# A change to a kernel

A Trainium2 kernel in Tile. Each change is traced through the code before it is run; then its result is given, and at the end why.

## The inputs

From the reference program:

~~~python
D_MODEL = 2048
BATCH = 1
SEQ = 256
DEPTH = 1
GRID_W = 64
CTX_LEN = 256
HEAD_DIM = 128
N_Q_HEADS = 16
N_KV_HEADS = 4
Q_PER_KV = N_Q_HEADS // N_KV_HEADS
WINDOW = 128
BLOCK = 128
ROPE_THETA = 10000.0
GLA_HEADS = 4
GLA_DK = D_MODEL // 2 // GLA_HEADS
GLA_DV = D_MODEL // GLA_HEADS
GLA_LOWRANK = 16
GLA_GATE_NORM = 16.0
GLA_CHUNK = 64
D_FF = 5632
CONV_W = 3
EPS = 1e-6
ATTN_WIDTH = N_Q_HEADS * HEAD_DIM
KV_WIDTH = N_KV_HEADS * HEAD_DIM
GLA_K_WIDTH = GLA_HEADS * GLA_DK
GLA_V_WIDTH = GLA_HEADS * GLA_DV
IN_SPLITS = (ATTN_WIDTH, KV_WIDTH, KV_WIDTH, GLA_K_WIDTH, GLA_K_WIDTH, GLA_V_WIDTH, GLA_V_WIDTH,
             GLA_LOWRANK, GLA_LOWRANK, D_MODEL, D_MODEL)
IN_WIDTH = sum(IN_SPLITS)
kernel_name = "hybrid_swa_gla_convffn_prefix_dit"
_drawn_inputs = setup_inputs
def setup_inputs(seed: int = 0) -> dict:
    key = jax.random.key(seed)
    ks = jax.random.split(key, 24)
    D, L = D_MODEL, DEPTH
    def nrm(k, shape, s):
        return jax.random.normal(k, shape, jnp.float32) * s
    return {
        "x": nrm(ks[0], (BATCH, SEQ, D), 1.0),
        "c": nrm(ks[1], (BATCH, D), 1.0),
        "ctx": nrm(ks[2], (BATCH, CTX_LEN, D), 1.0),
        "c_ctx": nrm(ks[3], (D,), 1.0),
        "w_mod": nrm(ks[4], (L, D, 6 * D), 0.5 * D ** -0.5),
        "b_mod": nrm(ks[5], (L, 6 * D), 0.02),
        "g_mix": 1.0 + nrm(ks[6], (L, D), 0.05),
        "w_in": nrm(ks[7], (L, D, IN_WIDTH), D ** -0.5),
        "q_norm": 1.0 + nrm(ks[8], (L, HEAD_DIM), 0.05),
        "k_norm": 1.0 + nrm(ks[9], (L, HEAD_DIM), 0.05),
        "attn_sink": nrm(ks[10], (L, N_Q_HEADS), 0.5),
        "w_gate_f": nrm(ks[11], (L, GLA_LOWRANK, GLA_K_WIDTH), GLA_LOWRANK ** -0.5),
        "b_gate_f": nrm(ks[12], (L, GLA_K_WIDTH), 0.1),
        "w_gate_b": nrm(ks[13], (L, GLA_LOWRANK, GLA_K_WIDTH), GLA_LOWRANK ** -0.5),
        "b_gate_b": nrm(ks[14], (L, GLA_K_WIDTH), 0.1),
        "gla_norm": 1.0 + nrm(ks[15], (L, GLA_DV), 0.05),
        "w_attn_o": nrm(ks[16], (L, ATTN_WIDTH, D), ATTN_WIDTH ** -0.5),
        "w_gla_o": nrm(ks[17], (L, GLA_V_WIDTH, D), GLA_V_WIDTH ** -0.5),
        "w_out": nrm(ks[18], (L, D, D), D ** -0.5),
        "g_ffn": 1.0 + nrm(ks[19], (L, D), 0.05),
        "w_up": nrm(ks[20], (L, D, 2 * D_FF), D ** -0.5),
        "conv_w": nrm(ks[21], (L, CONV_W, 2 * D_FF), CONV_W ** -0.5),
        "conv_b": nrm(ks[22], (L, 2 * D_FF), 0.02),
        "w_down": nrm(ks[23], (L, D_FF, D), D_FF ** -0.5),
    }
def setup_inputs(seed=0):
    import zlib
    import numpy as np
    out = dict(_drawn_inputs(seed))
    spreads = {}
    factors = {'b_mod': 2.771,
     'g_mix': 4.929,
     'q_norm': 8.0,
     'k_norm': 8.0,
     'attn_sink': 8.0,
     'w_gate_f': 3.885,
     'b_gate_f': 8.0,
     'w_gate_b': 4.315,
     'b_gate_b': 8.0,
     'gla_norm': 8.0,
     'g_ffn': 3.663,
     'conv_b': 8.0}
    for name, (base, spread) in spreads.items():
        noise = np.random.default_rng([zlib.crc32(name.encode()), seed]).standard_normal(out[name].shape)
        drawn = base * np.exp(spread * noise) if base else spread * noise
        out[name] = __import__('jax').numpy.asarray(drawn.astype(out[name].dtype))
    for name, factor in factors.items():
        out[name] = (out[name] * factor).astype(out[name].dtype)
    return out
~~~

## The kernel

This version passes the check below. Parts that the changes do not touch are left out, as marked.

~~~python
from contextlib import ExitStack
import numpy as np
import concourse.bass as bass
import concourse.tile as tile
from concourse import mybir
F32 = mybir.dt.float32
F32R = mybir.dt.float32r
U8 = mybir.dt.uint8
AF = mybir.ActivationFunctionType
ALU = mybir.AluOpType
AX = mybir.AxisListType
PSUM = bass.MemoryType.PSUM
P = 128
D = 2048
T = 256
KT = D // P
HD = 128
GRID_W = 64
EPS = 1e-6
NEG = -3.0e38
QA, KA, VA, QB, KB, VB, RB = 0, 2048, 2560, 3072, 4096, 5120, 7168
LR, GA, GB = 9216, 9248, 11296
DFF = 5632
SCALE = HD ** -0.5
def layer_kernel(ctx, tc, A, out):
    nc = tc.nc
    V, S, G, PE = nc.vector, nc.scalar, nc.gpsimd, nc.tensor
    pool = lambda *a, **k: ctx.enter_context(tc.tile_pool(*a, **k))
    cst = pool(name="cst", bufs=1)
    big = pool(name="big", bufs=16)
    wr = pool(name="wr", bufs=7)
    wh = pool(name="wh", bufs=3)
    f2 = pool(name="f2", bufs=1)
    sm = pool(name="sm", bufs=4)
    dram = pool(name="dram", bufs=1, space=bass.MemoryType.DRAM)
    acc = pool(name="acc", bufs=4, space=PSUM)
    ps = pool(name="ps", bufs=1, space=PSUM)
    w_in = A["w_in"][0]
    w_mod = A["w_mod"][0]
    F2_BUFS = {"fa": 4, "fb": 4, "fc": 6}
    def M(name, shape, dt=F32):
        return big.tile(shape, dt, name=name, tag="M")
    def W2(tag, name, shape, dt=F32):
        return f2.tile(shape, dt, name=name, tag=tag, bufs=F2_BUFS[tag])
    def bank(name, shape=(P, 512), side=False):
        return ps.tile(list(shape), F32, name=name, tag="side" if side else "main", bufs=3 if side else 1)
    def split(hi, lo, src):
        S.activation(hi, src, AF.Copy)
        return V.tensor_tensor(lo, src, hi.bitcast(F32), op=ALU.subtract).ins
    def in_order(*ins):
        for a, b in zip(ins, ins[1:]):
            tc.add_manual_dep(b, a.name, mybir.DependencyInfo(
                mybir.DependencyClass.NoSync, mybir.DependencyReason.DATA), reason="order")
    last, pin = [None], [None]
    opening = []
    def pe_seq(i):
        if opening and opening[0] is not i.ins:
            in_order(opening[0], i.ins)
            opening[:] = [i.ins]
        return i
    def mm(*a, **k):
        r = pe_seq(PE.matmul(*a, **k))
        last[0] = r.ins
        return r
    def after(i):
        if pin[0] is not None:
            tc.add_manual_dep(i.ins, pin[0].name, mybir.DependencyInfo(
                mybir.DependencyClass.NoSync, mybir.DependencyReason.DATA), reason="place among the products")
        return i
    def mm_b(*a, **k):
        return pe_seq(after(PE.matmul(*a, **k)))
    def turn_b(*a):
        return pe_seq(after(PE.transpose(*a)))
    chain = [None]
    def load(dst, src):
        d = nc.sync.dma_start(dst, src).ins
        if chain and chain[-1] is None:
            chain[:] = [d]
        elif chain:
            tc.add_manual_dep(d, chain[-1].name, mybir.DependencyInfo(
                mybir.DependencyClass.NoSync, mybir.DependencyReason.DATA), reason="order of loads")
            chain[:] = [d]
        return d
    ident = cst.tile([P, P], F32, name="ident")
    load(ident, A["k_ident"])
    x00 = M("x00", [P, D])
    load(x00, A["x"][0][0:P, :])
    crow = sm.tile([32, P], F32, name="crow", tag="t128", bufs=2)
    nc.scalar.dma_start(crow[0:16, :], A["c"][0].rearrange("(k p) -> k p", p=P))
    nc.scalar.dma_start(crow[16:32, :], A["c_ctx"].rearrange("(k p) -> k p", p=P))
    sel = cst.tile([P, 34], F32, name="sel")
    G.dma_start(sel, A["k_sel"])
    ones = cst.tile([P, P], F32, name="ones")
    V.memset(ones, 1.0)
    silu_c = S.activation(crow, crow, AF.Silu)
    with tc.issue_after(silu_c.ins):
        S.preload_act_table_set("natural_log_exp_and_others")
    cS = W2("fb", "cS", [P, KT, 32])
    V.memset(cS, 0.0)
    csd = dram.tile([KT, P], F32, name="csd")
    G.dma_start(csd, crow[0:16, :])
    pt = bank("pc0", (P, 32))
    PE.transpose(pt, crow, ident[:32, :32])
    for i in range(2):
        V.tensor_copy(cS[:, :, i], pt[:, 16 * i:16 * i + 16])
    def columns(name, parts, eng=G, put=None):
        rows = sm.tile([P, P], F32, name="rows", tag="t128", bufs=2)
        n = 0
        for ap in parts:
            k = ap.shape[0] // P
            eng.dma_start(rows[n:n + k, :], ap.rearrange("(k p) -> k p", p=P))
            n += k
        t = cst.tile([P, n], F32, name=name)
        def turn():
            pt = bank("pt_" + name, (P, P))
            turn_b(pt[:, :n], rows[:n, :], ident[:n, :n])
            V.tensor_copy(t, pt[:, :n])
        if put is None:
            turn()
        else:
            put(turn)
        return t
    turn_c1 = []
    c1 = columns("c1", [A["b_mod"][0], A["g_mix"][0], A["g_ffn"][0]], put=turn_c1.append)
    bmod, gmix, gffn = c1[:, 0:96], c1[:, 96:112], c1[:, 112:128]
    bg_steps = []
# ... lines 127 to 129 left out
    def defer(n, fn):
        later.append([n, fn])
    def flush():
        while later:
            later.pop(0)[1]()
    def aside():
        if beside:
            beside[2] += beside[1]
            while beside[2] >= 1.0:
                beside[2] -= 1.0
                next(beside[0], None)
    def midway():
        if beside:
            pin[0] = last[0]
            aside()
            pin[0] = None
    def tick():
# ... lines 147 to 154 left out
        bg_rate[1] += bg_rate[0]
        while bg_rate[1] >= 1.0 and bg_steps:
            bg_rate[1] -= 1.0
            bg_steps.pop(0)()
        pin[0] = None
    def wload(src):
        n = src.shape[0] // P
        raw = wr.tile([P, 2, 512], F32, name="raw", tag="raw")
        load(raw[:, 0:n, :], src.rearrange("(c p) d -> p c d", p=P))
        return raw
    hold, last_lo = [], [None]
    early, hold_hi = [], []
    def wsplit(src):
        if early and isinstance(early[0], tuple):
            return early.pop(0)
        return wsplit_raw(early.pop(0) if early else wload(src), src.shape[0] // P)
    def wsplit_raw(raw, n=2):
        with tc.high_priority():
            hi = wh.tile([P, 2, 512], F32R, name="whi", tag="whi")
            lo = wh.tile([P, 2, 512], F32R, name="wlo", tag="wlo")
            j = S.activation(hi[:, 0:n, :], raw[:, 0:n, :], AF.Copy).ins
            i = V.tensor_tensor(lo[:, 0:n, :], raw[:, 0:n, :], hi[:, 0:n, :].bitcast(F32), op=ALU.subtract).ins
            before = hold.pop(0) if hold else None
            if before is not None:
                in_order(before, i)
            before = hold_hi.pop(0) if hold_hi else None
            if before is not None:
                in_order(before, j)
            last_lo[0] = i
        return hi, lo
    def proj_nat(w, r0, c0, kts, lhs, evac, by_tile=False, mid=None):
        banks = [acc.tile([P, 512], F32, name="acc", tag="acc") for _ in lhs]
        mms = []
        for k0 in kts[::2]:
            tick()
            nk = min(2, kts[-1] + 1 - k0)
            hi, lo = wsplit(w[r0 + k0 * P:r0 + (k0 + nk) * P, c0:c0 + 512])
            def part0(i):
                for k in range(nk):
                    kt = k0 + k
                    ahi, alo = lhs[i](kt)
                    mm(banks[i], ahi, hi[:, k, :], start=(kt == kts[0]), stop=False)
                    mms.append(mm(banks[i], alo, hi[:, k, :], start=False, stop=False).ins)
            def part1(i):
                for k in range(nk):
                    kt = k0 + k
                    mms.append(mm(banks[i], lhs[i](kt)[0], lo[:, k, :], start=False,
                                         stop=(kt == kts[-1])).ins)
            if by_tile and k0 + nk > kts[-1]:
                for i in range(len(lhs)):
                    part0(i)
                    part1(i)
                    if i:
                        in_order(end, mms[-4])
                    end = mms[-1]
            else:
                for part in (part0, part1):
                    for i in range(len(lhs)):
                        part(i)
                    if part is part0:
                        (mid or midway)()
        for i in range(len(lhs)):
            evac(i, banks[i])
    def proj_T(w, c0, kts, rhs, evac, mid=None):
        n = len(rhs)
        per = 2 // n
        banks = [acc.tile([P, 512], F32, name="acc", tag="acc") for _ in range(4 // per)]
        for k0 in kts[::2]:
            tick()
            nk = min(2, kts[-1] + 1 - k0)
            hi, lo = wsplit(w[k0 * P:(k0 + nk) * P, c0:c0 + 512])
            for part in range(2):
                if part:
                    (mid or midway)()
                for f in range(4):
                    for k in range(nk):
                        kt = k0 + k
                        w_ = (lo if part else hi)[:, k, f * P:(f + 1) * P]
                        for i, r in enumerate(rhs):
                            b = (f % per) if n == 1 else i
                            o = banks[f // per][:, b * T:(b + 1) * T]
                            ahi, alo = r(kt)
                            mm(o, w_, ahi, start=(kt == kts[0] and b == 0 and part == 0),
                                      stop=(kt == kts[-1] and part == 1), skip_group_check=True)
                            if part == 0:
                                mm(o, w_, alo, start=False, stop=False, skip_group_check=True)
        for i in range(len(banks)):
            evac(i, banks[i])
    def proj_pair(w, c0, kts, pair, banks, evac):
        for k0 in kts[::2]:
            tick()
            nk = min(2, kts[-1] + 1 - k0)
            hi, lo = wsplit(w[k0 * P:(k0 + nk) * P, c0:c0 + 512])
            for f in range(4):
                for k in range(nk):
                    mm(banks[f], hi[:, k, f * P:(f + 1) * P], pair(k0 + k),
                                  start=(k0 + k == kts[0]), stop=False, skip_group_check=True)
            for f in range(4):
                for k in range(nk):
                    mm(banks[f][:, 0:T], lo[:, k, f * P:(f + 1) * P], pair(k0 + k)[:, 0, :],
                              start=False, stop=(k0 + k == kts[-1]), skip_group_check=True)
        for f in range(4):
            evac(f, banks[f])
    ALL = list(range(KT))
    def mod_both(part, t0, n, dst, put=None):
        a = []
        c0, w = part * D + t0 * P, n * P
        nk = 16 // n
        def step(k0):
            if k0 == 0:
                a.append(bank(f"pm{part}_{t0}", (P, w), side=True))
            raw = M("mraw", [P, nk, w])
            load(raw, w_mod[k0 * P:(k0 + nk) * P, c0:c0 + w].rearrange("(c p) d -> p c d", p=P))
            for k in range(nk):
                kt = k0 + k
                q = 32 * (kt % 4)
                mm_b(a[0][q:q + 32, :], cS[:, kt, :], raw[:, k, :], start=(kt < 4), stop=(kt >= 12))
            if k0 == KT - nk:
                tr = W2("fb", "mtr", [P, n, 4, 32])
                V.transpose(tr.rearrange("p a b c -> p (a b c)"), a[0])
                a.append(tr)
                if put is not None:
                    put(end)
        def end():
            pc = bank(f"pcol{part}_{t0}", (32, n * 4, 2))
            mm_b(pc, sel[:, 0:32], a[1].rearrange("p a b c -> p (a b) c")[:, :, 0:2], start=True, stop=True)
            pv = pc.rearrange("p (a b) c -> p b c a", b=4)
            for b4 in range(4):
                V.tensor_copy(dst[32 * b4:32 * b4 + 32, :, t0:t0 + n], pv[:, b4, :, :])
            b0 = part * 16 + t0
            d = dst[:, :, t0:t0 + n]
            V.tensor_tensor(d, d, bmod[:, b0:b0 + n].unsqueeze(1).to_broadcast([P, 2, n]), op=ALU.add)
        steps = [lambda k0=k0: step(k0) for k0 in range(0, KT, nk)]
        return steps if put is not None else steps + [end]
    def mod_latent(parts, begin=None):
        seq = [(part, dst, h, j) for h in range(2) for part, dst in parts for j in range(KT)]
        raws, row = {}, []
        def get(i):
            if 0 <= i < len(seq) and i not in raws:
                part, _, h, j = seq[i]
                raws[i] = wr.tile([P, 2, 512], F32, name="raw", tag="raw").rearrange("p a b -> p (a b)")
                load(raws[i], A["w_modT"][part - 2, h, j])
        def half(h):
            row[:] = [f2.tile([P, 1024], F32, name="csrow", tag="mod", bufs=1)]
            load(row[0], csd[8 * h:8 * h + 8, :].rearrange("k p -> (k p)").partition_broadcast(P))
        def step(i):
            part, dst, h, j = seq[i]
            get(i)
            get(i + 1)
            d = dst[:, j:j + 1]
            b0 = part * 16 + j
            i0 = V.tensor_tensor_reduce(out=raws[i], in0=raws[i], in1=row[0], scale=1.0,
                                        scalar=d if h else bmod[:, b0:b0 + 1],
                                        op0=ALU.mult, op1=ALU.add, accum_out=d).ins
            if begin is not None and i == 0:
                in_order(begin, i0)
            in_order(last_lo[0], i0)
        n = len(seq) // 2
        idle_ = lambda: None
        return ([lambda: half(0), idle_] + [lambda i=i: step(i) for i in range(n)]
                + [lambda: half(1), idle_] + [lambda i=i: step(i) for i in range(n, 2 * n)])
    def rows_from_cols(name, col):
        pt = bank("pt_" + name, (KT, P), side=True)
        turn_b(pt, col, ident)
        row = sm.tile([KT, P], F32, name="row", tag="t128", bufs=2)
        S.activation(row, pt, AF.Copy)
        d = dram.tile([KT, P], F32, name="d" + name)
        G.dma_start(d, row)
        r = M(name, [P, D])
        G.dma_start(r, d.rearrange("k p -> (k p)").partition_broadcast(P))
        return r
    shift1 = cst.tile([P, 2, KT], F32, name="shift1")
    scale1 = cst.tile([P, 2, KT], F32, name="scale1")
    shift2 = cst.tile([P, KT], F32, name="shift2")
    scale2 = cst.tile([P, KT], F32, name="scale2")
    gcol1 = cst.tile([P, KT], F32, name="gcol1")
    gcol2 = cst.tile([P, KT], F32, name="gcol2")
    def rms_scale(ss, n, shape):
        v = sm.tile(shape, F32, name="msq", tag="msq")
        r = sm.tile(shape, F32, name="rstd", tag="rstd")
        t = sm.tile(shape, F32, name="newt", tag="newt")
        V.tensor_scalar(v, ss, 1.0 / n, EPS, op0=ALU.mult, op1=ALU.add)
        S.activation(r, v, AF.Ln)
        S.activation(r, r, AF.Exp, scale=-0.5)
        V.tensor_tensor(t, r, r, op=ALU.mult)
        V.tensor_tensor(t, t, v, op=ALU.mult)
        V.tensor_scalar(t, t, -0.5, 1.5, op0=ALU.mult, op1=ALU.add)
        V.tensor_tensor(r, r, t, op=ALU.mult)
        return r
    groups = [(0, 2), (2, 2), (4, 4), (8, 4), (12, 4)]
    mods = [[mod_both(part, t0, n, dst, put) for part, dst in ((1, scale1), (0, shift1))]
            for (t0, n), put in zip(groups, [None, None] + 3 * [lambda fn: defer(0, fn)])]
    xr = [M(f"xr{i}", [P, 8, T]) for i in range(4)]
    rrow1 = []
    kbt = M("kb0", [P, 4, 512])
    vb0 = M("vb0", [P, 4, 512])
    def load_tokens(s):
        x = []
        for t in range(2):
            x_ = x00
            if s or t:
                x_ = M(f"x{s}{t}", [P, D])
                load(x_, A["ctx" if s else "x"][0][t * P:(t + 1) * P, :])
            x.append(x_)
        return x
    def square(eng, x_, t, ss):
        junk = (kbt, vb0)[t].rearrange("p a b -> p (a b)")
        if eng is S:
            return S.activation(junk, x_, AF.Square, accum_out=ss[:, t:t + 1]).ins
        return V.scalar_tensor_tensor(junk, x_, 1.0, x_, op0=ALU.mult, op1=ALU.mult,
                                      accum_out=ss[:, t:t + 1]).ins
    def turn_tokens(s, t, x_):
        for g in range(4):
            pt = bank("ptx", (P, 4, P), side=True)
            for k in range(4):
                kt = g * 4 + k
                i = PE.transpose(pt[:, k, :], x_[:, kt * P:(kt + 1) * P], ident)
                if not s + t + kt:
                    opening[:] = [i.ins]
                pe_seq(i)
            dst = xr[2 * s + g // 2][:, (g % 2) * 4:(g % 2) * 4 + 4, t * P:(t + 1) * P]
            if g % 2:
                i = V.tensor_copy(dst, pt).ins
            else:
                S.activation(dst, pt, AF.Copy)
        return i
    def factors(ss):
        cols = rms_scale(ss, D, [P, 2])
        dgs = [sm.tile([P, P], F32, name="dg", tag="t128", bufs=2) for _ in range(2)]
        for t in range(2):
            V.tensor_scalar(dgs[t], ident, cols[:, t:t + 1], None, op0=ALU.mult)
        return dgs
    def factor_row(s, dgs):
        pr = bank("pr", (P, T), side=True)
        for t in range(2):
            pe_seq(PE.matmul(pr[:, t * P:(t + 1) * P], ones[:, 0:P], dgs[t], start=True, stop=True))
        r = W2("fa", f"rrow{s}", [P, T])
        S.activation(r, pr, AF.Copy)
        rrow1.append(r)
    def h_tok(s, t):
        return lambda kt: (hh[s][kt // 8][:, kt % 8, t * P:(t + 1) * P],
                           hl[s][kt // 8][:, kt % 8, t * P:(t + 1) * P])
    def h_all(s):
        return lambda kt: (hh[s][kt // 8][:, kt % 8, :], hl[s][kt // 8][:, kt % 8, :])
    h_x = [h_tok(0, 0), h_tok(0, 1)]
    h_xc = h_x + [h_tok(1, 0), h_tok(1, 1)]
    def affine_split(hi, lo, xk, row, scale, shift):
        a = V.scalar_tensor_tensor(xk, xk, scale, row, op0=ALU.mult, op1=ALU.mult)
        S.activation(hi, xk, AF.Identity, bias=shift)
        b = V.scalar_tensor_tensor(lo, xk, shift, hi.bitcast(F32), op0=ALU.add, op1=ALU.subtract)
        return a.ins, b.ins
    def affine_scale(s, t0, n):
        sc = scale1[:, s, t0:t0 + n]
        V.scalar_tensor_tensor(sc, sc, 1.0, gmix[:, t0:t0 + n], op0=ALU.add, op1=ALU.mult)
        for kt in range(t0, t0 + n):
            xk = xr[2 * s + kt // 8][:, kt % 8, :]
            V.scalar_tensor_tensor(xk, xk, scale1[:, s, kt:kt + 1], rrow1[s], op0=ALU.mult, op1=ALU.mult)
    def affine_shift(s, t0, n):
        for kt in range(t0, t0 + n):
            xk = xr[2 * s + kt // 8][:, kt % 8, :]
            sh = shift1[:, s, kt:kt + 1]
            hi, lo = hh[s][kt // 8][:, kt % 8, :], hl[s][kt // 8][:, kt % 8, :]
            j = S.activation(hi, xk, AF.Identity, bias=sh).ins
            i = V.scalar_tensor_tensor(lo, xk, sh, hi.bitcast(F32), op0=ALU.add, op1=ALU.subtract).ins
        return i, j
    def add_to(dst, first):
        def evac(i, b):
            if first:
                S.activation(dst(i), b, AF.Copy)
            else:
                V.tensor_tensor(dst(i), dst(i), b, op=ALU.add)
        return evac
    hh, hl = [[], []], [[], []]
    def more_h(half):
        for s in range(2):
            hh[s].append(M(f"h{s}{half}hi", [P, 8, T], F32R))
            hl[s].append(M(f"h{s}{half}lo", [P, 8, T], F32R))
    warm = acc.tile([P, 512], F32, name="warm", tag="acc")
    def idle(n):
        for _ in range(n):
            pe_seq(PE.transpose(warm[:, 0:P], ident, ident))
    x_t = load_tokens(0)
    sums = [sm.tile([P, 2], F32, name="ss0", tag="ss0", bufs=2) for _ in range(2)]
    square(S, x_t[0], 0, sums[0])
    i = turn_tokens(0, 0, x_t[0])
    in_order(i, square(V, x_t[1], 1, sums[0]))
    turn_tokens(0, 1, x_t[1])
    turn_c1[0]()
    (a0, a1, ea), (b0, b1, eb) = mods[0]
    a0()
    dgs = factors(sums[0])
    a1()
    factor_row(0, dgs)
    idle(8)
    ea()
    b0()
    affine_scale(0, *groups[0])
    idle(12)
    b1()
    idle(6)
    eb()
    idle(14)
    more_h(0)
    qb0 = [W2("fc", "qb0", [P, 512]) for _ in range(4)]
    kts = ALL[0:2]
    early.extend(wload(w_in[0:2 * P, QB + j * 512:QB + j * 512 + 512]) for j in range(2))
    x_t = load_tokens(1)
    raws = [wload(w_in[0:2 * P, c:c + 512]) for c in (KB, VB)]
    i, j = affine_shift(0, *groups[0])
    hold.append(i)
    hold_hi.extend([None, j])
    proj_T(w_in, QB, kts, [h_all(0)], add_to(lambda i: qb0[i], True))
    sq0 = square(S, x_t[0], 0, sums[1])
    sq1 = square(V, x_t[1], 1, sums[1])
    proj_T(w_in, QB + 512, kts, [h_all(0)], add_to(lambda i: qb0[2 + i], True))
    in_order(last_lo[0], sq1)
    hold_hi.append(sq0)
    hold.append(sq1)
    early.append(wsplit_raw(raws[0]))
    dgs = factors(sums[1])
    for t in range(2):
        turn_tokens(1, t, x_t[t])
    early.append(wsplit_raw(raws[1]))
    (a0, a1, ea), (b0, b1, eb) = mods[1]
    a0()
    factor_row(1, dgs)
    a1()
    affine_scale(1, *groups[0])
    affine_shift(1, *groups[0])
    def mid_k():
        ea()
        b0()
        for s in range(2):
            affine_scale(s, *groups[1])
    def mid_v():
        eb()
        hi.append(affine_shift(0, *groups[1])[1])
    def evac_v(i, b):
        if i < 2:
            V.tensor_copy(vb0[:, i, :], b)
        else:
            in_order(hi[0], S.activation(vb0[:, i, :], b, AF.Copy).ins)
    hi = []
    proj_T(w_in, KB, kts, [h_all(0), h_all(1)], add_to(lambda i: kbt[:, i, :], True), mid=mid_k)
    b1()
    early.extend(wload(w_in[2 * P:4 * P, c:c + 512]) for c in (QB, QB + 512, KB, VB))
    proj_nat(w_in, 0, VB, kts, h_xc, evac_v, mid=mid_v)
    affine_shift(1, *groups[1])
    for gi, (t0, n) in enumerate(groups):
        if gi == 0:
            continue
        kts = ALL[t0:t0 + n]
        flush()
        while bg_steps:
            bg_steps.pop(0)()
        flush()
        if gi + 1 < len(groups):
            bg_steps.extend(mods[gi + 1][0] + mods[gi + 1][1])
            ticks = 4 * ((n + 1) // 2)
            bg_rate[:] = [(1.4 if gi > 1 else 1.0) * len(bg_steps) / ticks + 0.01, 0.0]
        if t0 == 8:
            more_h(1)
        for s in range(2):
            if gi > 1:
                affine_scale(s, t0, n)
                affine_shift(s, t0, n)
            if s == 0:
                for j in range(2):
                    proj_T(w_in, QB + j * 512, kts, [h_all(0)], add_to(lambda i, j=j: qb0[2 * j + i], False))
        proj_T(w_in, KB, kts, [h_all(0), h_all(1)], add_to(lambda i: kbt[:, i, :], False))
        proj_nat(w_in, 0, VB, kts, h_xc, add_to(lambda i: vb0[:, i, :], False), mid=flush if gi == 1 else None)
        opening.clear()
    chain.clear()
    cw0 = columns("cw0", [A["conv_w"][0, 0], A["b_gate_f"][0], A["b_gate_b"][0]])
    nbg = cw0[:, 88:104]
    V.tensor_scalar(nbg, nbg, -1.0, None, op0=ALU.mult)
    lmask = cst.tile([P, 7, P], U8, name="lmask")
    lm = M("lm", [P, 7, P])
    G.dma_start(lm, A["k_lmask"])
    V.tensor_copy(lmask, lm)
    wtm = M("wtm", [P, 1024])
    for j in range(4):
        G.dma_start(wtm[32 * j:32 * j + 16, :], A["w_gate_f"][0])
        G.dma_start(wtm[32 * j + 16:32 * j + 32, :], A["w_gate_b"][0])
    wgl = M("wgl", [P, 2048], F32R)
    wg = wgl[:, 0:1024]
    lr = wgl[:, 1024:2048].rearrange("p (d t) -> p d t", d=2)
    S.activation(wg, wtm, AF.Copy)
    V.tensor_tensor(wg[64:P, :], wtm[64:P, :], wg[64:P, :].bitcast(F32), op=ALU.subtract)
    wlr = W2("fb", "wlr", [P, KT, 32])
    G.dma_start(wlr, w_in[:, LR:LR + 32].rearrange("(k p) d -> p k d", p=P))
    pl = bank("plr")
    for k4 in range(4):
        for s in range(2):
            for part in (hh, hl):
                for k in range(4):
                    kt = 4 * k4 + k
                    PE.matmul(pl[32 * k:32 * k + 32, s * T:(s + 1) * T], wlr[:, kt, :],
                              part[s][kt // 8][:, kt % 8, :].bitcast(F32),
                              start=(k4 == 0 and s == 0 and part is hh),
                              stop=(k4 == 3 and part is hl), skip_group_check=True)
    lrp = W2("fb", "lrp", [P, 512])
    S.activation(lrp, pl, AF.Copy)
    pl = bank("plr2")
    for j in range(4):
        PE.matmul(pl[32 * j:32 * j + 32, :], sel[:, 0:32], lrp, start=True, stop=True)
    for d in range(2):
        mk = sel[:, 32 + d:33 + d]
        S.activation(lr[:, d, :], pl, AF.Identity, scale=mk)
        for q in (32, 96):
            r = lr[q:q + 32, d, :]
            V.scalar_tensor_tensor(r, pl[q:q + 32, :], mk[q:q + 32, :], r.bitcast(F32),
                                   op0=ALU.mult, op1=ALU.subtract)
    ssg = sm.tile([P, 4, 2], F32, name="ssg", bufs=1)
    og = []
    def q_evac(half):
        def eq(i, b):
            S.activation(qbt[:, half * 4 + 2 * i:half * 4 + 2 * i + 2, :],
                         b.rearrange("p (f t) -> p f t", f=2), AF.Copy, scale=1.0 / 16)
        return eq
    def gla_A(h, kb, qb, res):
        k_ = kb[:, (h % 2) * 2:(h % 2) * 2 + 2, 0:T]
        kc = kb[:, (h % 2) * 2:(h % 2) * 2 + 2, T:2 * T]
        q_ = qb[:, 2 * h:2 * h + 2, :]
        R = M("segs", [P, 4, 2, T])
        PF, SB, SX, PX = (R[:, i] for i in range(4))
        G.memset(R[:, 2:4], 0.0)
        gc = []
        for d in range(2):
            g_ = W2("fc", "gc", [P, 2, T])
            for dt in range(2):
                f = 2 * h + dt
                pz = bank("pz", side=True)
                mm_b(pz, wg[:, f * P:(f + 1) * P], lr[:, d, :], start=True, stop=True)
                b = nbg[:, d * 8 + f:d * 8 + f + 1]
                e = W2("fb", "ge", [P, 512])
                S.activation(e, pz, AF.Abs, scale=-1.0, bias=b)
                mn = W2("fb", "gm", [P, 512])
                S.activation(mn, pz, AF.Relu, scale=-1.0, bias=b)
                S.activation(e, e, AF.Exp, scale=-1.0)
                S.activation(e, e, AF.Ln, bias=ones[:, 0:1])
                V.tensor_tensor((PF if d == 0 else SB)[:, dt, :], mn[:, 0:T], e[:, 0:T], op=ALU.add)
                G.tensor_tensor(g_[:, dt, :], mn[:, T:2 * T], e[:, T:2 * T], op=ALU.add)
            gc.append(g_)
            yield
        at = sm.tile([P, 2, P], F32, name="at", tag="at", bufs=1)
        pa = bank("pa", (P, 2, P), side=True)
        for t in range(2):
            for dt in range(2):
                mm_b(pa[:, t, :], k_[:, dt, t * P:(t + 1) * P], q_[:, dt, t * P:(t + 1) * P],
                          start=(dt == 0), stop=(dt == 1))
        V.tensor_scalar(at, pa, 2.0, None, op0=ALU.mult)
        def halves(x, m):
            v = x.rearrange("p d (n two h) -> p (d n) two h", two=2, h=m)
            return v[:, :, 0, :], v[:, :, 1, :]
        def products(lv, q2, k2):
            pa = bank("pa", (P, 2, P), side=True)
            for t in range(2):
                tq = t if lv < 7 else 1 - t
                for dt in range(2):
                    mm_b(pa[:, t, :], k2[:, dt, t * P:(t + 1) * P],
                              q2[:, dt, tq * P:(tq + 1) * P], start=(dt == 0), stop=(dt == 1))
            if lv < 7:
                V.copy_predicated(at, lmask[:, lv:lv + 1, :].to_broadcast([P, 2, P]), pa)
            else:
                split(ats[0][:, 0], ats[0][:, 1], at)
                split(ats[1][:, 0], ats[1][:, 1], pa)
# ... lines 622 to 658 left out
        tot = sm.tile([P, 2], F32, name="tot", tag="tot", bufs=2)
# ... lines 660 to 666 left out
        for dt in range(2):
            S.activation(kf[:, dt, :], kf[:, dt, :], AF.Exp, scale=1.0 / 16, bias=tot[:, dt:dt + 1])
        S.activation(kg, kg, AF.Exp, scale=-1.0 / 16)
        V.tensor_tensor(kf, kf, kc, op=ALU.mult)
        V.tensor_tensor(kg, kg, kc, op=ALU.mult)
        yield
        yield
        pa = bank("pa", (P, 2, T), side=True)
        for t in range(2):
            for i, (kk, qq) in enumerate(((kf, q2), (kg, q3))):
                for dt in range(2):
                    mm_b(pa[:, t, :], kk[:, dt, t * P:(t + 1) * P], qq[:, dt, :],
                              start=(i == 0 and dt == 0), stop=(i == 1 and dt == 1))
        atc = [W2("fc", "atc", [P, 2, T], F32R) for _ in range(2)]
        split(atc[0], atc[1], pa)
        res.extend((ats, atc))
    def gla_o(h, a, vh, vl):
# ... lines 684 to 686 left out
        for t in range(2):
            po = bank("po", side=True)
            n = 0
            for s in range(4):
# ... lines 691 to 696 left out
                for x_, y_ in ((ah, vh), (ah, vl), (al, vh)):
                    mm_b(po, x_, y_[:, s, :], start=(n == 0), stop=(n == 11))
                    n += 1
            S.activation(og[h // 2][:, h % 2, t, :], po, AF.Copy)
            junk = W2("fb", "junk", [P, 512])
            S.activation(junk, po, AF.Square, accum_out=ssg[:, h, t:t + 1])
    def v_block(c0, name):
        vh, vl = M(name + "h", [P, 4, 512], F32R), M(name + "l", [P, 4, 512], F32R)
        proj_nat(w_in, 0, c0, ALL, h_xc, lambda i, b: split(vh[:, i, :], vl[:, i, :], b))
        return vh, vl
    bg_steps.extend(mod_latent(((3, shift2), (4, scale2), (2, gcol1))))
# ... lines 708 to 711 left out
    def with_gla(h, kb, block):
        res = []
        beside[:] = [gla_A(h, kb, qbt, res), 0.85, 0.0]
        v = block()
        for _ in beside[0]:
            pass
        beside.clear()
        return res, v
    def kb_block():
        kb = M("kb1", [P, 4, 512])
        proj_T(w_in, KB + 512, ALL, [h_all(0), h_all(1)], lambda i, b: S.activation(kb[:, i, :], b, AF.Copy))
        return kb
    a, kb1 = with_gla(0, kbt, kb_block)
# ... lines 725 to 739 left out
    G.dma_start(rope, A["k_rope"])
    norms = W2("fb", "norms", [P, 2, P])
    G.dma_start(norms[:, 0, :], A["q_norm"][0].partition_broadcast(P))
    G.dma_start(norms[:, 1, :], A["k_norm"][0].partition_broadcast(P))
    sink = cst.tile([P, 16], F32, name="sink")
# ... lines 745 to 751 left out
    def norm_rope(b, r, t, tag):
# ... lines 753 to 756 left out
        s4 = sm.tile([P, 4], F32, name="s4", tag="s4")
        V.tensor_reduce(s4, sq.rearrange("p (h d) -> p h d", h=4), op=ALU.add, axis=AX.X)
        r4 = rms_scale(s4, HD, [P, 4])
        V.tensor_tensor(y, y, r4.unsqueeze(2).to_broadcast([P, 4, P]), op=ALU.mult)
# ... lines 761 to 768 left out
        V.tensor_tensor(z, z, y, op=ALU.add)
        return z
    kTh, kTl = M("kTh", [P, 4, 512], F32R), M("kTl", [P, 4, 512], F32R)
    def ka_evac(i, b):
        z = norm_rope(b, rk if i < 2 else None, i % 2, "fa")
        def turn():
            pt = bank("ptk", (P, 4, P))
            for h in range(4):
                turn_b(pt[:, h, :], z[:, h, :], ident)
            split(kTh[:, :, i * P:(i + 1) * P], kTl[:, :, i * P:(i + 1) * P], pt)
        defer(2 + i, turn)
# ... lines 780 to 783 left out
    def qa_block(g):
        qT = M("qT", [P, 2, 4, T], F32R)
        def evac(t, b):
            z = norm_rope(b, rq, t, "fc")
            def turn():
                pt = bank("ptq", (P, 4, P))
                for h in range(4):
                    turn_b(pt[:, h, :], z[:, h, :], ident)
                split(qT[:, 0, :, t * P:(t + 1) * P], qT[:, 1, :, t * P:(t + 1) * P], pt)
            defer(2 + t, turn)
        proj_nat(w_in, 0, QA + g * 512, ALL, h_x, evac)
        return qT
    def attend(g, qT):
# ... lines 797 to 799 left out
        for t in range(2):
            mx = sm.tile([P, 4], F32, name="mx", tag="mx")
            es = sm.tile([P, 4], F32, name="es", tag="es")
            ds_ = sm.tile([P, 4], F32, name="ds", tag="ds")
# ... lines 804 to 849 left out
    def ga_block():
        proj_nat(w_in, 0, GA, ALL, h_x, lambda t, b: S.activation(m1[0][t], b, AF.Copy))
# ... lines 852 to 854 left out
        for _ in beside[0]:
# ... lines 856 to 863 left out
    def to_T(src, hi, lo, j, t):
        pt = bank("pto", (P, 4, P), side=True)
        for k in range(4):
            turn_b(pt[:, k, :], src[:, k * P:(k + 1) * P], ident)
        q4 = slice((j % 2) * 4, (j % 2) * 4 + 4)
        split(hi[j // 2][:, q4, t * P:(t + 1) * P], lo[j // 2][:, q4, t * P:(t + 1) * P], pt)
    for j in range(4):
        def rb_evac(t, b, j=j):
            o_ = og[j // 2][:, j % 2, t, :]
            s_ = W2("fc", "sr", [P, 512])
            S.activation(s_, b, AF.Silu)
            V.scalar_tensor_tensor(o_, o_, rg[:, j, t:t + 1], glan, op0=ALU.mult, op1=ALU.mult)
            V.tensor_tensor(s_, s_, o_, op=ALU.mult)
            defer(4 + t, lambda: to_T(s_, gh, gl, j, t))
        proj_nat(w_in, 0, RB + j * 512, ALL, h_x, rb_evac)
    def tok(hi, lo, t):
        return lambda kt: (hi[kt // 8][:, kt % 8, t * P:(t + 1) * P],
                           lo[kt // 8][:, kt % 8, t * P:(t + 1) * P])
# ... lines 882 to 888 left out
    for j in range(4):
        if j:
            m1.append([W2("fc", "m1", [P, 512]) for _ in range(2)])
            proj_nat(w_in, 0, GA + j * 512, ALL, h_x, lambda t, b: S.activation(m1[-1][t], b, AF.Sigmoid))
        a1 = m1[-1]
        a2 = [W2("fc", "m2", [P, 512]) for _ in range(2)]
        def at_evac(t, b, a1=a1, j=j):
            if j == 0:
                S.activation(a1[t], a1[t], AF.Sigmoid)
            V.tensor_tensor(a1[t], b, a1[t], op=ALU.mult)
        proj_nat(A["w_attn_o"][0], 0, j * 512, ALL, [tok(oh, ol, 0), tok(oh, ol, 1)], at_evac)
        proj_nat(w_in, 0, GB + j * 512, ALL, h_x,
                 lambda t, b, a2=a2: sig.append(S.activation(a2[t], b, AF.Sigmoid)))
        def mg_evac(t, b, j=j, a1=a1, a2=a2):
            V.tensor_tensor(a2[t], b, a2[t], op=ALU.mult)
            V.tensor_tensor(a2[t], a2[t], a1[t], op=ALU.add)
            defer(3 + t, lambda: to_T(a2[t], mh, ml, j, t))
        proj_nat(A["w_gla_o"][0], 0, j * 512, ALL, [tok(gh, gl, 0), tok(gh, gl, 1)], mg_evac)
    with tc.issue_after(sig[-1].ins):
        S.preload_act_table_set("natural_log_exp_and_others")
# ... lines 909 to 916 left out
    V.scalar_tensor_tensor(scale2, scale2, 1.0, gffn, op0=ALU.add, op1=ALU.mult)
    ub = sm.tile([P, 4], F32, name="ub", bufs=1)
    def shifted(f, h):
        raw = wr.tile([P, 2, 512], F32, name="raw", tag="raw").rearrange("p a b -> p (a b)")
        load(raw, A["w_upT"][f, h])
        i = V.tensor_tensor_reduce(out=raw, in0=raw, in1=srow[0][:, h * 1024:h * 1024 + 1024], scale=1.0,
                                   scalar=ub[:, f:f + 1] if h else 0.0,
                                   op0=ALU.mult, op1=ALU.add, accum_out=ub[:, f:f + 1]).ins
        in_order(last_lo[0], i)
# ... lines 926 to 928 left out
    ss1 = sm.tile([P, 2, 4], F32, name="ss1", bufs=1)
    added, turned = [], []
    s1 = sm.tile([P, 2], F32, name="s1", bufs=1)
    def first_sums():
        V.tensor_reduce(s1, ss1[:, :, 0:3], op=ALU.add, axis=AX.X)
        V.tensor_scalar(s1, s1, 1.0 / D, EPS, op0=ALU.mult, op1=ALU.add)
    for j in range(4):
# ... lines 936 to 939 left out
        def wo_evac(t, b, j=j):
# ... lines 941 to 945 left out
            def turn():
                pt = bank("ptx1", (P, 4, P), side=True)
                for k in range(4):
                    turned[:] = [turn_b(pt[:, k, :], x1[t][:, j * 512 + k * P:j * 512 + (k + 1) * P],
                                              ident).ins]
                dst = x1T[j // 2][:, (j % 2) * 4:(j % 2) * 4 + 4, t * P:(t + 1) * P]
                S.activation(dst, pt, AF.Copy)
                if t == 0:
                    return
                for kt in range(4 * j, 4 * j + 4):
                    xk, sc = x1T[kt // 8][:, kt % 8, :], scale2[:, kt:kt + 1]
                    hi, lo = xs[j][:, kt % 4, 0, :], xs[j][:, kt % 4, 1, :]
                    S.activation(hi, xk, AF.Identity, scale=sc)
                    V.scalar_tensor_tensor(lo, xk, sc, hi.bitcast(F32), op0=ALU.mult, op1=ALU.subtract)
            defer((3 if j < 3 else 1) + t, turn)
        proj_nat(A["w_out"][0], 0, j * 512, ALL, [tok(mh, ml, 0), tok(mh, ml, 1)], wo_evac,
                 by_tile=(j == 3))
    fac = sm.tile([P, 2, 4], F32, name="fac", bufs=1)
    rrow = W2("fb", "rrow", [P, T])
    small, dgs = [], []
    for t in range(2):
        v_, r_, q_, c_ = (fac[:, t, i:i + 1] for i in range(4))
        x_ = ss1[:, t, 3:4]
        small.append(V.tensor_scalar(v_, x_, 1.0 / D, s1[:, t:t + 1], op0=ALU.mult, op1=ALU.add).ins)
        S.activation(r_, x_, AF.Ln, scale=1.0 / D, bias=s1[:, t:t + 1])
        S.activation(r_, r_, AF.Exp, scale=-0.5)
        small.append(V.scalar_tensor_tensor(q_, r_, r_, v_, op0=ALU.mult, op1=ALU.mult).ins)
        small.append(V.tensor_scalar(c_, q_, -0.5, 1.5, op0=ALU.mult, op1=ALU.add).ins)
        dg = sm.tile([P, P], F32, name="dg", tag="t128", bufs=2)
        small.append(V.tensor_scalar(dg, ident, r_, c_, op0=ALU.mult, op1=ALU.mult).ins)
# ... lines 976 to 978 left out
    def second_norm():
        pr = bank("pr2", (P, T), side=True)
        for t in range(2):
            mm_b(pr[:, t * P:(t + 1) * P], ones[:, 0:P], dgs[t], start=True, stop=True)
        S.activation(rrow, pr, AF.Copy)
        for kt in range(KT):
            affine_split(h2[kt // 4][:, kt % 4, 0, :], h2[kt // 4][:, kt % 4, 1, :], x1T[kt // 8][:, kt % 8, :],
                         rrow, scale2[:, kt:kt + 1], shift2[:, kt:kt + 1])
# ... lines 987 to 989 left out
    def up_banks(side):
        if side == 0:
            return [acc.tile([P, 512], F32, name="acc", tag="acc") for _ in range(4)]
        return [bank("accs", side=(f > 0)) for f in range(4)]
    cb, = more
    w_up, w_down = A["w_up"][0], A["w_down"][0]
    for half, blocks in enumerate((range(0, 6), range(6, 11))):
# ... lines 997 to 999 left out
        for i, j in enumerate(blocks):
            u = [[W2("fc", "u", [P, 2, T]) for _ in range(2)] for _ in range(2)]
            def up_evac(f, b, side, j=j, u=u, i=i, ah=ah, al=al):
                p_ = f // 2
                uu = u[side][p_]
                d = uu[:, f % 2, :]
                fi = side * 44 + j * 4 + f
                us = W2("fa", "us", [P, T])
                S.activation(us, b[:, T:2 * T], AF.Copy)
                V.tensor_tensor(us, b[:, 0:T], us, op=ALU.add)
                if fi < 4:
                    V.tensor_tensor(us, us, rrow, op=ALU.mult)
                    S.activation(us, us, AF.Identity, bias=ub[:, f:f + 1])
                S.activation(d, us, AF.Identity, scale=cw1[:, fi:fi + 1], bias=cb[:, fi:fi + 1])
                V.scalar_tensor_tensor(d[:, 1:T], us[:, 0:T - 1], cw0[:, fi:fi + 1], d[:, 1:T],
                                       op0=ALU.mult, op1=ALU.add)
                V.scalar_tensor_tensor(d[:, 0:T - 1], us[:, 1:T], cw2[:, fi:fi + 1], d[:, 0:T - 1],
                                       op0=ALU.mult, op1=ALU.add)
                if f % 2 == 0:
                    return
                if side == 0:
                    S.activation(uu, uu, AF.Silu)
                else:
                    V.tensor_tensor(uu, uu, u[0][p_], op=ALU.mult)
                    q = slice((i % 2) * 4 + 2 * p_, (i % 2) * 4 + 2 * p_ + 2)
                    split(ah[i // 2][:, q, :], al[i // 2][:, q, :], uu)
            for side in range(2):
                src = h2 if j or side else xs
                proj_pair(w_up, side * DFF + j * 512, ALL, lambda kt, src=src: src[kt // 4][:, kt % 4, :, :],
                          up_banks(side), lambda f, b, side=side: up_evac(f, b, side))
        if half == 0:
            assert not bg_steps
# ... lines 1032 to 1034 left out
        for j in range(4):
            def dn_evac(t, b, j=j, half=half, gate2=gate2):
                js = slice(j * 512, (j + 1) * 512)
                y = W2("fc", "yd", [P, 512])
                a_ = V.tensor_tensor(y, b, gate2[:, js], op=ALU.mult).ins
                if half == 0:
                    V.tensor_tensor(x1[t][:, js], x1[t][:, js], y, op=ALU.add)
                else:
                    if j == 3:
                        in_order(*ends, a_)
                    ends[:] = [V.tensor_tensor(y, x1[t][:, js], y, op=ALU.add).ins]
                    nc.sync.dma_start(out[0, t * P:(t + 1) * P, js], y)
            proj_nat(w_down, blocks[0] * 512, j * 512, list(range(n * 4)), [tok(ah, al, 0), tok(ah, al, 1)],
                     dn_evac, by_tile=(half == 1 and j == 3))
def _consts():
    p = np.arange(P)
    ident = np.eye(P, dtype=np.float32)
    sel = np.zeros((P, 34), np.float32)
    sel[p, p % 32] = 1.0
    sel[:, 32] = p % 32 < 16
    sel[:, 33] = p % 32 >= 16
    lmask = np.zeros((P, 7, P), np.float32)
    for lv in range(7):
        lmask[:, lv, :] = ((p[:, None] >> lv) ^ (p[None, :] >> lv)) == 1
    amask = np.zeros((P, 2, 512), np.float32)
    amask[:, 0, P:2 * P] = np.where(p[None, :] <= p[:, None], 0.0, NEG)
    amask[:, 1, 0:P] = np.where(p[None, :] >= p[:, None], 0.0, NEG)
    t = np.arange(T)
    n_freq = HD // 4
    inv = (np.float32(10000.0) ** (-np.arange(n_freq, dtype=np.float32) / np.float32(n_freq))).astype(np.float32)
    row = (t // GRID_W).astype(np.float32)
    col = (t % GRID_W).astype(np.float32)
    ang = np.concatenate([row[:, None] * inv, col[:, None] * inv], axis=1).astype(np.float32)
    c, s = np.cos(ang), np.sin(ang)
    tab = np.stack([np.concatenate([c, c], 1), np.concatenate([-s, s], 1)], axis=1).astype(np.float32)
    rope = np.ascontiguousarray(tab.reshape(2, P, 2, P).transpose(1, 0, 2, 3))
    return {"k_ident": ident, "k_sel": sel, "k_lmask": lmask,
            "k_amask": amask, "k_rope": rope}
_INS = ["x", "c", "ctx", "c_ctx", "w_mod", "b_mod", "g_mix", "w_in", "q_norm", "k_norm", "attn_sink",
        "w_gate_f", "b_gate_f", "w_gate_b", "b_gate_b", "gla_norm", "w_attn_o", "w_gla_o", "w_out",
        "g_ffn", "w_up", "conv_w", "conv_b", "w_down"]
def kernel(**inputs):
    import concourse.bacc as bacc
    from concourse.bass_utils import run_bass_kernel_spmd
    nc = bacc.Bacc("TRN2", target_bir_lowering=False, num_devices=1,
                   dynamic_dma_scratch_size=4096)
    arrays, aps = {}, {}
    data = {n: np.asarray(inputs[n]) for n in _INS}
    w_mod = np.asarray(data["w_mod"])
    data["w_modT"] = w_mod[0, :, 2 * D:].T.reshape(4, KT, P, 2, 1024).transpose(0, 3, 1, 2, 4)
    data["w_mod"] = w_mod[:, :, :2 * D]
    data["w_upT"] = data["w_up"][0, :, 0:512].T.reshape(4, P, 2, 1024).transpose(0, 2, 1, 3)
    data.update(_consts())
    for name, v in data.items():
        a = np.ascontiguousarray(v)
        arrays[f"in_{name}"] = a
        aps[name] = nc.dram_tensor(f"in_{name}", a.shape, mybir.dt.from_np(a.dtype), kind="ExternalInput").ap()
    out = nc.dram_tensor("out_0", (1, T, D), F32, kind="ExternalOutput").ap()
    with tile.TileContext(nc) as tc:
        with ExitStack() as ctx:
            layer_kernel(ctx, tc, aps, out)
    r = run_bass_kernel_spmd(nc, [arrays], core_ids=[0])
    return r.results[0]["out_0"]
~~~

## The check

Each version is built for the chip and then run in the instruction-level simulator with its race detector on. The run must end, and the outputs must be finite and agree with the reference within bounds. A version can fail by a data race, a semaphore race, a deadlock, NaN or inf, wrong values, a read of memory that it has not written, or a refusal by the build. The simulator fills memory that was never written with NaN and refuses most reads of bytes that still belong to an earlier tile. Tile gives a tile its slot at its first write; tiles of one tag take their slots in the order in which the code first writes them, while other ready work may be reordered; a deadlock over slots is found when the kernel is built. The race detector takes semaphore waits and drains, with what follows from them, as order. Queue order serves between TensorE's matmuls and transposes, except in the row-tile case below; on another engine it does not order a compute instruction's write after an earlier compute instruction's read, whatever the distance. It also counts as data races, when nothing orders them, two engines on one PSUM bank and 32-partition quadrant, reads included; two matmuls from different row tiles of one tiling mode into one bank and quadrant; and two Pool instructions in which different Q7 cores both read or both write the same 16 partitions, the cores being counted from each operand's start partition. A wait on an engine's compute instruction covers its earlier compute instructions. Most reads of SBUF or PSUM bytes last written under another tensor's name are refused, padding included.

## Change 1, to the kernel above

~~~diff
--- before.py
+++ after.py
@@ -276,7 +276,7 @@
                 if put is not None:
                     put(end)
         def end():
-            pc = bank(f"pcol{part}_{t0}", (32, n * 4, 2))
+            pc = bank(f"pcol{part}_{t0}", (32, n * 4, 2), side=True)
             mm_b(pc, sel[:, 0:32], a[1].rearrange("p a b c -> p (a b) c")[:, :, 0:2], start=True, stop=True)
             pv = pc.rearrange("p (a b) c -> p b c a", b=4)
             for b4 in range(4):
@@ -460,6 +460,16 @@
     early.extend(wload(w_in[0:2 * P, QB + j * 512:QB + j * 512 + 512]) for j in range(2))
     x_t = load_tokens(1)
     raws = [wload(w_in[0:2 * P, c:c + 512]) for c in (KB, VB)]
+    wlr = W2("fb", "wlr", [P, KT, 32])
+    load(wlr.rearrange("p k d -> p (k d)"), A["k_wlr"])
+    pl = bank("plr")
+    def low_rank(kts):
+        for kt in kts:
+            q = 32 * (kt % 4)
+            for s in range(2):
+                pe_seq(PE.matmul(pl[q:q + 32, s * T:(s + 1) * T], wlr[:, kt, :],
+                                 xr[2 * s + kt // 8][:, kt % 8, :], start=(kt < 4 and s == 0),
+                                 stop=(kt >= 12), skip_group_check=True))
     i, j = affine_shift(0, *groups[0])
     hold.append(i)
     hold_hi.extend([None, j])
@@ -500,6 +510,7 @@
     early.extend(wload(w_in[2 * P:4 * P, c:c + 512]) for c in (QB, QB + 512, KB, VB))
     proj_nat(w_in, 0, VB, kts, h_xc, evac_v, mid=mid_v)
     affine_shift(1, *groups[1])
+    low_rank(kts)
     for gi, (t0, n) in enumerate(groups):
         if gi == 0:
             continue
@@ -523,11 +534,11 @@
                     proj_T(w_in, QB + j * 512, kts, [h_all(0)], add_to(lambda i, j=j: qb0[2 * j + i], False))
         proj_T(w_in, KB, kts, [h_all(0), h_all(1)], add_to(lambda i: kbt[:, i, :], False))
         proj_nat(w_in, 0, VB, kts, h_xc, add_to(lambda i: vb0[:, i, :], False), mid=flush if gi == 1 else None)
+        low_rank(kts)
         opening.clear()
     chain.clear()
-    cw0 = columns("cw0", [A["conv_w"][0, 0], A["b_gate_f"][0], A["b_gate_b"][0]])
+    cw0 = columns("cw0", [A["conv_w"][0, 0], A["b_gate_f"][0], A["b_gate_b"][0]], put=turn_c1.append)
     nbg = cw0[:, 88:104]
-    V.tensor_scalar(nbg, nbg, -1.0, None, op0=ALU.mult)
     lmask = cst.tile([P, 7, P], U8, name="lmask")
     lm = M("lm", [P, 7, P])
     G.dma_start(lm, A["k_lmask"])
@@ -541,20 +552,17 @@
     lr = wgl[:, 1024:2048].rearrange("p (d t) -> p d t", d=2)
     S.activation(wg, wtm, AF.Copy)
     V.tensor_tensor(wg[64:P, :], wtm[64:P, :], wg[64:P, :].bitcast(F32), op=ALU.subtract)
-    wlr = W2("fb", "wlr", [P, KT, 32])
-    G.dma_start(wlr, w_in[:, LR:LR + 32].rearrange("(k p) d -> p k d", p=P))
-    pl = bank("plr")
-    for k4 in range(4):
-        for s in range(2):
-            for part in (hh, hl):
-                for k in range(4):
-                    kt = 4 * k4 + k
-                    PE.matmul(pl[32 * k:32 * k + 32, s * T:(s + 1) * T], wlr[:, kt, :],
-                              part[s][kt // 8][:, kt % 8, :].bitcast(F32),
-                              start=(k4 == 0 and s == 0 and part is hh),
-                              stop=(k4 == 3 and part is hl), skip_group_check=True)
+    pb = bank("plb", (P, 2), side=True)
+    for kt in ALL:
+        q = 32 * (kt % 4)
+        PE.matmul(pb[q:q + 32, :], wlr[:, kt, :], shift1[:, :, kt], start=(kt < 4), stop=(kt >= 12))
+    pbs = sm.tile([P, 2], F32, name="pbs", bufs=1)
+    S.activation(pbs, pb, AF.Copy)
     lrp = W2("fb", "lrp", [P, 512])
-    S.activation(lrp, pl, AF.Copy)
+    for s in range(2):
+        S.activation(lrp[:, s * T:(s + 1) * T], pl[:, s * T:(s + 1) * T], AF.Identity, bias=pbs[:, s:s + 1])
+    turn_c1[1]()
+    V.tensor_scalar(nbg, nbg, -1.0, None, op0=ALU.mult)
     pl = bank("plr2")
     for j in range(4):
         PE.matmul(pl[32 * j:32 * j + 32, :], sel[:, 0:32], lrp, start=True, stop=True)
@@ -1084,6 +1092,7 @@
     data["w_modT"] = w_mod[0, :, 2 * D:].T.reshape(4, KT, P, 2, 1024).transpose(0, 3, 1, 2, 4)
     data["w_mod"] = w_mod[:, :, :2 * D]
     data["w_upT"] = data["w_up"][0, :, 0:512].T.reshape(4, P, 2, 1024).transpose(0, 2, 1, 3)
+    data["k_wlr"] = data["w_in"][0, :, LR:LR + 32].reshape(KT, P, 32).transpose(1, 0, 2).reshape(P, KT * 32)
     data.update(_consts())
     for name, v in data.items():
         a = np.ascontiguousarray(v)
~~~

### Trace

1. The hunks, in order.
 - `end()`: tile `pcol…` moves from tag "main" (1 bank) to "side" (3 banks).
 - Opening: `wlr` (tag "fb", 2 KiB) is loaded early on the sync queue from the new `k_wlr`; `pl = bank("plr")` takes the one main bank; `low_rank` is defined, reading `xr` instead of `hh`/`hl`.
 - `low_rank(kts)` is called once after the first group and once per later group.
 - `cw0`: its transpose is deferred with `put=turn_c1.append`; the negation of `nbg` moves down.
 - The old `wlr` DMA and 64 matmuls go; new are `plb` (side), `pbs` (sm), `lrp` from two biased activations, `turn_c1[1]()` and the negation.
 - Host: `data["k_wlr"]`.

2. Is `pcol` safe among the three side banks? In `mods[1]` the side sequence is eight `ptx`, `pm1_2`, `pr`, `pcol1_2`, `pm0_2`, `pcol0_2`. `pm0_2` needs one of the three before it freed. `pm1_2` is freed by `V.transpose(tr…, a[0])`, whose inputs finish at `a1()`, ahead of `ea()`. `pr` is freed by an ACT copy, `pcol` by four V copies. None of those readers needs a later PE instruction. In the background groups at most two `pm` tiles and one `pcol` are open. The matmul still writes 32 partitions by `n*4*2` columns, 128 bytes at n=4, so it fits a bank. No wait points forward.

3. Who else wants the main bank while `plr` is held? It is held from the first `low_rank` to the two activations into `lrp`. The printed callers without `side=True` are `pc0` and `pt_c1`, both earlier: `turn_c1[0]()` runs before `a0()`. `pt_cw0` would have fallen inside the hold, but its turn is now `turn_c1[1]()`, after the last read of `pl`. `pcol` has moved, and `ptx`, `pr`, `pm`, `plb` are side. `plr2` comes after `pt_cw0`, which a V copy frees. So the single slot passes plr, pt_cw0, plr2 in code order. `tick` is partly left out; the steps and deferred functions it can be given at this stage are printed and take no main bank.

4. Does `turn_c1[1]` exist and have its data? `turn_c1` gets `c1`'s turn first, then `cw0`'s, so index 1 is right. `rows` holds 88+8+8 = 104 rows, all loaded by `columns` before `put(turn)`. It keeps one "t128" slot of two until the turn, and no t128 tile lies between. `nbg = cw0[:, 88:104]` is only a view; the negation follows the copy that writes it, and `gla_A` reads it later. Closed.

5. The "fb" tag has 4 slots. `cS` takes one, the two `mtr` of `mods[0]` two, `wlr` the fourth. `mods[1]`'s first `mtr` needs the release from `ea()` of `mods[0]`, long issued. From then on `cS` and `wlr` hold two, leaving two for `mtr`. In a background group at most the scale `mtr` and the shift `mtr` await their `end`, which is two; by the `flush()` at the top of the next group both ends have run, before that group's steps are queued. The third `mtr` therefore finds a slot. `lrp` comes when `cS` has had its last reader. No cycle.

6. The sync chain: `wlr` goes after the four `wload`s and the tokens. Four of seven raw slots are used there, and its fb slot is free. It needs nothing from later loads. The shapes are `[128, 512]` on both sides; the host array is 16 by 128 by 32, transposed to (p, k, d), matching `wlr[:, kt, :]`. LR = 9216 equals 2048+512+512+1024+1024+2048+2048. `aps` is filled from every entry of `data`, so `A["k_wlr"]` exists.

7. Do the `low_rank` operands hold the right values? `affine_scale` writes `xk` in place as x·scale·r; `affine_shift` only reads `xk`, giving hi+lo = xk+shift. Hence the old product equals w·xk + w·shift, and `plb` supplies the second term. First trip: kts = [0, 1], q = 0 and 32, xr[0] and xr[2], scaled before by `affine_scale(0, …)` and `affine_scale(1, …)` of group 0. Second: kts = [2, 3], q = 64 and 96, scaled in `mid_k`. Middle: kt = 8 reads xr[1] and xr[3] slice 0, scaled in that group's `affine_scale`. Last: kt = 15, q = 96, slice 7. Every slice is read after its scaling and never rewritten before its release.

8. Written-bits in `plr`: for each quadrant the first matmul is s=0 with kt = q/32 and start. The Trainium skill's PSUM page says this clears the bits of the whole bank on that quadrant, so s=1 must come after it and overwrites where bits are clear. Can s=1 be moved ahead of s=0, or the start land late? kt 0 to 3 fall in the first two groups, before `opening.clear()`, and `pe_seq` chains each PE instruction to the previous one. Columns 0–255 and 256–511 of each quadrant are thus set up in order; kt 4 to 15 add. Quadrants are independent of each other. All contractions use 128 rows, so there are no differing row tiles.

9. `plb`: kt 0 to 3 start quadrants 0 to 3, the rest accumulate, kt 12 to 15 stop; all 128 partitions by 2 columns are written. It is the pattern of `pm`, which also lacks `skip_group_check`. The moving operand `shift1[:, :, kt]` is [128, 2] fp32 in SBUF with element step 16, along the partition: legal. `shift1` is complete for all kt after the last `flush()` in the group loop.

10. Evacuation: `pbs` is ACT reading PSUM into SBUF, then the bias `pbs[:, s:s+1]` is a [128,1] pointer. Row q+d of `pb` matches row q+d of `pl`: each is that quadrant's partial sum over its own kt. The `sel` matmul then sums the four quadrants, so partial biases add to the full one. Is same-engine read-after-write of `pbs` ordered? The Trainium skill's VectorE page measured a stale ScalarE accumulator used as the next scale without a wait; here Tile emits the wait, as both are tracked tiles. The two reads of `pl` are ACT only, after the PE's last write, and `plb` is another bank.

11. M slots: `xr` now lives until `low_rank` of its group. From t0=8 the worst count is 4 `xr` + `kb0` + `vb0` + 8 h tiles = 14 of 16, with two for `mraw`. After the loop `lm` and `wtm` follow and `wgl` waits at most for `xr` or `lm`, which depend on earlier work. No cycle.

12. Space: the new `pbs` costs 32 padded bytes per partition; fb size is unchanged. The printed pools come near the limit (big 131072, wr 28672, wh 24576), but cst and sm allocations are partly left out, so the total cannot be formed. The growth is tiny.

13. Removed waits: the old matmuls waited on `hh`/`hl`, which other readers still keep ordered; the G DMA of `wlr` had no other user. `pl` rebinding to `plr2` comes after the last `low_rank`.

14. Weighing: no fault was met. The riskiest new access is the long-lived main bank, closed by `put=turn_c1.append` together with `side=True` in `end()`. What remains is the unformed SBUF total. The forecast is a pass.

Verdict before the run: it passes the check (chance of passing: 88 in 100).

### Result

The version passed the check. It also gave the right result on a Trainium2 chip.

## Why change 1 passed

A near version deadlocked:

~~~text
DeadlockException: Deadlock detected!
Tile csrow_7484 (needed by I-7485, InstDMACopy from kernel.py::76) is waiting for a slot of tag 'mod' of pool 'f2' (bufs=1); all of that tag's slots are held by csrow_2386.
Tile rows_7537 (needed by I-7538, InstDMACopy from kernel.py::111) is waiting for a slot of tag 't128' of pool 'sm' (bufs=2); all of that tag's slots are held by rows_2058, rows_7534.
Tile pcol1_4_743 (needed by I-744, InstMatmult from kernel.py::71) is waiting for a slot of tag 'main' of pool 'ps' (bufs=1); all of that tag's slots are held by plr_321.
[cut]
~~~

From that version to this one:

~~~diff
--- before.py
+++ after.py
@@ -277,5 +277,5 @@
                     put(end)
         def end():
-            pc = bank(f"pcol{part}_{t0}", (32, n * 4, 2))
+            pc = bank(f"pcol{part}_{t0}", (32, n * 4, 2), side=True)
             mm_b(pc, sel[:, 0:32], a[1].rearrange("p a b c -> p (a b) c")[:, :, 0:2], start=True, stop=True)
             pv = pc.rearrange("p (a b) c -> p b c a", b=4)
~~~

`plr` is the tile that could have jammed the kernel. It holds the only "main" bank, since `bank` gives that tag `bufs=1`. It takes the bank at its first write, the first `low_rank(kts)`, and gives it up after the two activations that fill `lrp`, behind the last group's `low_rank(kts)`.

Between those points the groups from t0 = 4 on run `end()` for both parts. Its matmul into `pcol…` feeds `scale1` and `shift1`. `affine_scale` needs `scale1` before it writes the `xr` slices that the later `low_rank` matmuls read. Were `pcol` also "main", it would wait for `plr`, and `plr` would wait, through those slices, for `pcol`.

`bank(f"pcol{part}_{t0}", (32, n * 4, 2), side=True)` breaks that ring: `pcol` takes one of three side banks, whose readers depend on nothing later. The near version lacks only that argument, and its message names the pair: `pcol1_4_743` waits for tag 'main', held by `plr_321`. The pcols of t0 = 0 and 2 come before `plr`'s first write, so t0 = 4 is the first to block. The `csrow` and `rows` waits are likely downstream.

The one-slot rule comes from the code and the message. `put=turn_c1.append` likewise keeps `pt_cw0` out of the hold; a run without it is not run.

The trace in hindsight. The forecast was right. Step 3 decided it: it lists who wants the main bank during `plr`'s hold and finds `pcol` moved and `pt_cw0` deferred; step 2 shows that the side banks carry the extra tile. Step 3's list of the printed callers without `side=True` is incomplete: it leaves out `ptk`, `ptq` and the f = 0 tile of `accs`, which come after `plr2` and so outside the hold.

Step 3 rested partly on `tick`, partly left out, and step 12 could not form the SBUF total. The pass settles both for this build: every slot found its turn and the space sufficed. The run on the chip also bears out the quadrant starts of step 8 and the bias sum of step 10.

To carry over. When a change makes a PSUM tile live across a loop in a tag with one buffer, list every tile of that tag first written inside that span, deferred closures included, and check that the tile's release does not depend on any of them.
